# A change to a kernel

A Trainium2 kernel in raw Bass. Each change is traced through the code before it is run; then its result is given, and at the end why.

## The inputs

From the reference program:

~~~python
D_MODEL = 1024
BATCH = 1
SEQ = 256
DEPTH = 2
GRID_W = 64
CTX_LEN = 256
HEAD_DIM = 64
ROPE_FREQS = HEAD_DIM // 4
ROPE_THETA = 10000.0
ATTN_SCALE = HEAD_DIM ** -0.5
NEG_INF = -1e30
Q_BLOCK = 128
WINDOW = 128
A_HEADS = 8
A_KV = 2
W_HEADS = 8
W_KV = 2
HY_WIDTH = 512
HY_SHORT = 3
HY_BANDS = 16
HY_EMB = 1 + 2 * HY_BANDS
HY_HIDDEN = 64
HY_TARGET = 1e-2
HY_FAST_DECAY = 0.3
HY_SLOW_DECAY = 1.5
N_BRANCH = 3
N_GROUPS = 4
EXPERTS_PER_GROUP = 4
N_EXPERTS = N_GROUPS * EXPERTS_PER_GROUP
TOP_K = 2
D_EXPERT = 512
N_MOD = 6
EPS = 1e-6
IN_SPLITS = (A_HEADS * HEAD_DIM, A_KV * HEAD_DIM, A_KV * HEAD_DIM, 3 * HY_WIDTH,
             W_HEADS * HEAD_DIM, W_KV * HEAD_DIM, W_KV * HEAD_DIM, N_BRANCH * D_MODEL)
IN_OFFSETS = tuple(int(o) for o in np.cumsum(IN_SPLITS)[:-1])
D_IN = int(sum(IN_SPLITS))
F32 = jnp.float32
kernel_name = 'hybrid_flow_trunk'
~~~

The reference program's inputs, by name, type and shape:

~~~text
x: float32 [1, 256, 1024]
c: float32 [1, 1024]
ctx: float32 [1, 256, 1024]
c_ctx: float32 [1024]
ada_w: float32 [2, 1024, 6144]
ada_b: float32 [2, 6144]
norm1_g: float32 [2, 1024]
norm2_g: float32 [2, 1024]
w_in: float32 [2, 1024, 6144]
qk_g: float32 [2, 4, 64]
hy_short_w: float32 [2, 3, 1536]
hy_short_b: float32 [2, 1536]
hy_f_w1: float32 [2, 33, 64]
hy_f_b1: float32 [2, 64]
hy_f_freq: float32 [2, 64]
hy_f_w2: float32 [2, 64, 64]
hy_f_b2: float32 [2, 64]
hy_f_w3: float32 [2, 64, 1024]
hy_bias: float32 [2, 512]
sinks: float32 [2, 8]
w_branch: float32 [2, 3, 512, 1024]
w_out: float32 [2, 1024, 1024]
router_g_w: float32 [2, 1024, 4]
router_g_b: float32 [2, 4]
router_e_w: float32 [2, 1024, 16]
router_e_b: float32 [2, 16]
exp_w1: float32 [2, 16, 1024, 512]
exp_w3: float32 [2, 16, 1024, 512]
exp_w2: float32 [2, 16, 512, 1024]
~~~

## The kernel

This version passes the check below. Parts that the changes do not touch are left out, as marked.

~~~python
from contextlib import ExitStack
import numpy as np
import concourse.bass as bass
from concourse import mybir
F32 = mybir.dt.float32
F32R = mybir.dt.float32r
BF16 = mybir.dt.bfloat16
ALU = mybir.AluOpType
ACT = mybir.ActivationFunctionType
AX_X = mybir.AxisListType.X
P = 128
D = 1024
KD = D // P
SEQ = 256
LAYERS = 2
HD = 64
# ... lines 17 to 19 left out
NEXP = 16
NGRP = 4
DE = 512
FE = DE // P
HID = 64
EMB = 33
SLOTS = 3
SLOT = KD * 512
TT = 4
# ... lines 29 to 34 left out
    def link(ins, sem=None, value=None):
        if sem is None:
            count[0] += 1
            sem, value = own, count[0]
        ins.then_inc(sem, 1)
        engine.wait_ge(sem, value)
# ... lines 41 to 48 left out
def attention_steps(l):
    units = attention_units(l)
    steps = []
    for i in range(len(units) + LAG_O + 2):
        if i < len(units):
            steps.append(("S", *units[i]))
        if 0 <= i - LAG_O < len(units):
            steps.append(("O", *units[i - LAG_O]))
        if 0 <= i - LAG_PT < len(units):
            steps.append(("PT", *units[i - LAG_PT]))
        j = i - LAG_O - 2
# ... lines 60 to 75 stand in the diff
        t = turn.get(banks, 0)
        turn[banks] = t + 1
        b = banks[t % len(banks)]
        at[key] = (b, count[b])
        count[b] += 1
    for l in range(LAYERS):
        T = tiles_of(l)
        add((l, "PR"), ALLB)
        if l == 0:
            add((l, "C"), ALLB)
# ... lines 86 to 137 left out
        for k in range(KD):
# ... lines 139 to 142 left out
            for half in range(2):
                add((l, "GB", 1, s, half), ALLB)
        for t in range(T):
            for half in range(2):
# ... lines 147 to 162 stand in the diff
            per[(l, b)] = count[b] - before[b]
            count[b] += (NEXP - 1) * per[(l, b)]
        for i, (t, half) in enumerate(scatters):
            add((l, "SCL", t, half), SC_BANKS[i % 3:i % 3 + 1])
    return at, per
def weight_loads():
    out = []
    for l in range(LAYERS):
        for j in range(12):
            out.append(((l, "ADA", j), (l, "MOD", j)))
        for what in ("QA", "KV", "QW"):
            out.append(((l, what, 0), (l, what, (TT if what == "KV" else tiles_of(l)) - 1)))
# ... lines 175 to 180 left out
        for half in range(2):
# ... lines 182 to 186 left out
def build(nc, x, c, ctx_in, c_ctx, ada_w, ada_b, norm1_g, norm2_g, w_in, qk_g, hy_short_w, hy_short_b, hy_f_w1,
# ... lines 188 to 190 left out
    fill_at, fills_per_expert = plan_fills()
    loads = weight_loads()
    load_no = {key: n for n, (key, _) in enumerate(loads)}
    loaded_at, total = [], [0] * SLOTS
    for n, (key, _) in enumerate(loads):
        total[n % SLOTS] += 32 if key[1] == "KV" else 16
        loaded_at.append(total[n % SLOTS])
    with ExitStack() as stack:
        def sb(name, shape):
            return stack.enter_context(nc.sbuf_tensor(name, shape, F32))
        def sem(name):
            return stack.enter_context(nc.semaphore(name))
        ps = [stack.enter_context(nc.psum_tensor(f"bank{b}", [P, 512], F32)) for b in range(8)]
        X = sb("X", [P, TT, D])
        HT = sb("HT", [P, KD, TT * P])
# ... lines 206 to 215 stand in the diff
        ident = sb("ident", [P, P])
        ones = sb("ones", [P, P])
        ident_b = stack.enter_context(nc.sbuf_tensor("ident_b", [P, P], BF16))
        DF = sb("DF", [P, 2, 6 * P])
# ... lines 220 to 238 left out
        ST = sb("ST", [P, 64])
        HS = sb("HS", [P, 2, 4, HEADS])
        AT = sb("AT", [P, 2, 5, HEADS])
        NMX = sb("NMX", [P, 4])
        CMB = sb("CMB", [P, TT, NEXP])
        CE = sb("CE", [P, TT])
        TRI = sb("TRI", [P, P])
        IOTA = sb("IOTA", [P, P])
        POS = sb("POS", [P, TT, NEXP + 1])
        CMBX = sb("CMBX", [P, TT, NEXP + 1])
        PCOL = sb("PCOL", [P, TT])
        FLAG = stack.enter_context(nc.sbuf_tensor("FLAG", [P, 1], mybir.dt.int32))
        HALF = sb("HALF", [P, 16])
        KS = KSG[:, :].rearrange("p (m n) -> p m n", m=5)
        GB = KSG[:, 0:2 * D].rearrange("p (s d) -> p s d", s=2)
# ... lines 254 to 260 stand in the diff
        DEC = R3[:, 0:2048].rearrange("p (t h n) -> p t h n", t=2, h=2)
        W3 = R3[0:HID, 2048:3072]
        FH = R3[:, 3072:5120].rearrange("p (t h n) -> p t h n", t=2, h=2)
        FAB = R3[:, 5120:7168].rearrange("p (t h n) -> p t h n", t=2, h=2)
        FN = R3[:, 7168:7680]
        Z = R3[0:EMB, 7680:7936]
        FT = R3[0:HID, 7936:9216].rearrange("p (a n) -> p a n", a=5)
        QT = R3[:, 0:4096].rearrange("p (a c n) -> p a c n", a=2, c=4)
        KN = YA[:, :, :].rearrange("p a (b n) -> p (a b) n", b=2)
        KT = R3[:, 4096:5120].rearrange("p (a n) -> p a n", a=2)
        V = R3[:, 5120:6144].rearrange("p (t a n) -> p t a n", t=TT, a=2)
        QN = R3[:, 6144:8192].rearrange("p (t n) -> p t n", t=4)
# ... lines 273 to 285 stand in the diff
        bank_free = [sem(f"bank_free{b}") for b in range(8)]
        slot_loaded = [sem(f"slot_loaded{s}") for s in range(SLOTS)]
        consts_loaded = sem("consts_loaded")
        early_loaded = sem("early_loaded")
# ... lines 290 to 293 left out
        dve_steps = sem("dve_steps")
# ... lines 295 to 318 left out
        logits_ready = sem("logits_ready")
        logits_exp = sem("logits_exp")
        sel_ready = sem("sel_ready")
        places_ready = sem("places_ready")
# ... lines 323 to 328 stand in the diff
        over_free = [[sem(f"over_free{l}_{b}") for b in range(8)] for l in range(LAYERS)]
        over_steps = [sem(f"over_steps{l}") for l in range(LAYERS)]
        over_loaded = [[sem(f"over_loaded{l}_{s}") for s in range(3)] for l in range(LAYERS)]
        experts_done = sem("experts_done")
        def bank(key):
            return ps[fill_at[key][0]]
        def wait_bank(eng, key, more=0):
            b, n = fill_at[key]
            if n:
                eng.wait_ge(bank_free[b], more + n)
        def wait_full(eng, key, more=0):
            b, n = fill_at[key]
            eng.wait_ge(bank_full[b], more + n + 1)
        def wait_read(eng, key, more=0):
            b, n = fill_at[key]
            eng.wait_ge(bank_free[b], more + n + 1)
        def turn(key, e, n):
            return e * fills_per_expert[(key[0], fill_at[key][0])] + n
        def wait_bank_e(eng, key, e):
            b, n = fill_at[key]
            eng.wait_ge(bank_free[b], turn(key, e, n))
        def wait_full_e(eng, key, e, back=0):
            b, n = fill_at[key]
            eng.wait_ge(bank_full[b], turn(key, e, n + 1 - back * fills_per_expert[(key[0], b)]))
        def wait_read_e(eng, key, e, back=0):
            b, n = fill_at[key]
            eng.wait_ge(bank_free[b], turn(key, e, n + 1 - back * fills_per_expert[(key[0], b)]))
# ... lines 356 to 360 left out
        def full(ins, key):
            ins.then_inc(bank_full[fill_at[key][0]], 1)
        def slot_of(key):
            return load_no[key] % SLOTS
        def wait_slot(eng, key, more=0):
            n = load_no[key]
            eng.wait_ge(slot_loaded[n % SLOTS], more + loaded_at[n])
        def slot(key):
            return ring[:, slot_of(key), :]
        def slot_kn(key):
            return slot(key).rearrange("p (k n) -> p k n", k=KD)
# ... lines 372 to 387 left out
        seqs = {}
        for l in range(LAYERS):
            for s in range(tiles_of(l) // 2):
# ... lines 391 to 396 stand in the diff
            return (0 if l == 0 else 2 * T0) + 2 * t + half
        block = stack.enter_context(nc.Block())
        @block.sync
        def _(sp):
# ... lines 401 to 417 left out
            def expert_source(l, what, e):
                w = {"W1": exp_w1, "W3": exp_w3, "W2": exp_w2}[what]
                return w[l, e].rearrange("(k p) n -> p k n", p=P)
            def wait_free(l, n, more=None):
                if n < SLOTS:
                    return
                key, last = loads[n - SLOTS]
                wait_full(sp, last)
            for l in range(LAYERS):
                T = tiles_of(l)
                for n, (key, _) in enumerate(loads):
                    if key[0] != l or key[1] in ("W1", "W3", "W2"):
# ... lines 430 to 439 stand in the diff
                        dst = slot(key).rearrange("p (k a n) -> p k a n", k=KD, a=2)
                        for a in range(2):
                            n0 = 512 + 2304 * a
                            src = w_in[l].rearrange("(k p) n -> p k n", p=P)[:, :, n0:n0 + 256]
                            sp.dma_start(dst[:, :, a, :], src).then_inc(slot_loaded[n % SLOTS], 16)
                        continue
                    kk = 4 if key[1] == "BR" else KD
                    sp.dma_start(slot(key).rearrange("p (k n) -> p k n", k=kk), source(key)) \
                        .then_inc(slot_loaded[n % SLOTS], 16)
                    if key[1:] == ("ADA", 2):
                        if l:
                            wait_full(sp, (l - 1, "SCL", tiles_of(l - 1) - 1, 1))
                        sp.dma_start(Z, k_z).then_inc(filter_loaded, 16)
                        sp.dma_start(W3, hy_f_w3[l]).then_inc(filter_loaded, 16)
                        sp.dma_start(DEC, k_decay.rearrange("(t p) h n -> p t h n", p=P)).then_inc(filter_loaded, 16)
                        if l == 0:
                            sp.dma_start(X[:, 0:2, :], x[0].rearrange("(t p) d -> p t d", p=P)).then_inc(x_loaded, 16)
                            sp.dma_start(X[:, 2:4, :], ctx_in[0].rearrange("(t p) d -> p t d", p=P)).then_inc(x_loaded, 16)
                for what in ("W1", "W3", "W2"):
                    n = load_no[(l, what, 0)]
                    wait_free(l, n)
                    kk = FE if what == "W2" else KD
                    sp.dma_start(slot((l, what, 0)).rearrange("p (k n) -> p k n", k=kk), expert_source(l, what, 0)) \
                        .then_inc(slot_loaded[n % SLOTS], 16)
# ... lines 464 to 470 stand in the diff
                sp.wait_ge(flag_ready, l + 1)
                over = sp.value_load(FLAG[0:1, 0:1], min_val=0, max_val=1)
                with sp.If(over > 0):
                    wait_full_e(sp, (l, "Y", 1), NEXP - 1)
                    for j, what in enumerate(("W1", "W3", "W2")):
                        kk = FE if what == "W2" else KD
                        sp.dma_start(ring[:, j, :].rearrange("p (k n) -> p k n", k=kk), expert_source(l, what, 0)) \
                            .then_inc(over_loaded[l][j], 16)
                    with sp.Fori(1, NEXP) as e:
                        for j, what in enumerate(("W1", "W3", "W2")):
                            b, n, per = over_bank(("Y", T - 1, 1) if what == "W2" else ("H3", FE - 1), T)
                            sp.wait_ge(over_full[l][b], e * per + (n + 1 - per))
# ... lines 483 to 485 left out
                    for key in (("H3", FE - 1), ("Y", T - 1, 1)):
                        b, n, per = over_bank(key, T)
                        sp.wait_ge(over_full[l][b], NEXP * per)
            for t in range(2):
                sp.wait_ge(experts_done, T0 + t + 1)
                sp.dma_start(out[0, t * P:(t + 1) * P, :], X[:, t, :]).then_inc(out_stored, 16)
            sp.wait_ge(out_stored, 32)
        @block.gpsimd
        def _(pool):
# ... lines 495 to 511 left out
            for l in range(LAYERS):
                rms_rows(l, 0)
                for what in ("QA", "KV", "QW"):
                    for t in range(TT if what == "KV" else tiles_of(l)):
                        rms_heads(l, what, t)
                rms_rows(l, 1)
                for t in range(tiles_of(l)):
                    for half in range(2):
                        cols = slice(512 * half, 512 * half + 512)
# ... lines 521 to 526 stand in the diff
            def read(ins, key, more=0):
                b, n = fill_at[key]
                link(ins, bank_free[b], more + n + 1)
            def layer_rows(l):
# ... lines 531 to 569 left out
            for dst, src in early:
                act.dma_start(dst, src).then_inc(early_loaded, 16)
            for dst, src in late:
                act.dma_start(dst, src).then_inc(params_loaded, 16)
            act.wait_ge(early_loaded, 16 * EARLY)
            link(nc.scalar.activation(CR[:, :], CR[:, :], ACT.Silu), cond_ready, 1)
            def norm_squares(l, norm):
                T = TT if not norm else tiles_of(l)
                for t in range(T):
# ... lines 579 to 584 left out
                    if norm and t == 0:
                        wait_full(act, (l, "BR", 2, KD - 1))
                    link(nc.scalar.activation(XN[:, t, :], X[:, t, :], ACT.Square, accum_out=ST[:, t:t + 1]),
                                squares, row_no(l, norm, t) + 1)
            def head_square(l, what, t):
# ... lines 590 to 592 left out
                if what == "KV":
                    b = bank(key)
                    for kind in range(2):
                        link(nc.scalar.copy(V[:, t, kind, :], b[:, 256 * kind + 128:256 * kind + 256]))
                if i >= 2:
                    act.wait_ge(head_sums, i - 1)
                link(nc.scalar.activation(TMP[:, i % 2, :], bank(key)[:, :], ACT.Square), head_squares, i + 1)
            def copy_out(dst, key, src=None):
                wait_full(act, key)
                read(nc.scalar.copy(dst, bank(key)[:, :] if src is None else src), key)
            def copy_gates(l, which):
# ... lines 604 to 609 stand in the diff
                for j in range(12):
                    key = (l, "MOD", j)
                    wait_full(act, key)
                    src = bank(key)[:, 0:4 * WIDE].rearrange("p (m r s) -> p m r s", m=4, s=2)[:, :, 0, :]
                    read(nc.scalar.copy(MOD[:, 4 * j:4 * j + 4, :], src), key)
# ... lines 615 to 673 left out
                for j, b in enumerate((1, 0, 2)):
                    for ch in range(KD):
# ... lines 676 to 678 left out
                        if i >= 0:
                            wait_read(act, (l, "BR", (1, 0, 2)[i // KD], i % KD))
# ... lines 681 to 683 left out
                for t in range(T):
                    for half in range(2):
                        key = (l, "TK", t, half)
                        wait_full(act, key)
                        link(nc.scalar.copy(TOK[0][:, t, 512 * half:512 * half + 512], bank(key)[:, :]),
                             tok_high, tok_no(l, t, half) + 1)
                act.wait_ge(logits_ready, l + 1)
                link(nc.scalar.activation(RT[:, 1, 0:T, 0:5], RT[:, 0, 0:T, 0:5], ACT.Exp), logits_exp, l + 1)
                for t in range(T):
                    for half in range(2):
                        cols = slice(512 * half, 512 * half + 512)
# ... lines 695 to 715 stand in the diff
                        nc.scalar.copy(YP[0][0:C, 512 * half:512 * half + 512], bank(key)[0:C, :]) \
                            .then_inc(y_rounded, 1)
                act.wait_ge(flag_ready, l + 1)
                over = act.value_load(FLAG[0:1, 0:1], min_val=0, max_val=1)
                with act.If(over > 0):
                    with act.Fori(0, NEXP) as e:
                        for i in range(FE):
                            b, n, per = over_bank(("H1", i), T)
                            act.wait_ge(over_full[l][b], e * per + (n + 1))
                            b2, n2, _ = over_bank(("H3", (i - 2) % FE), T)
                            act.wait_ge(over_free[l][b2], e * per + (n2 + 2 - (per if i < 2 else 0)))
                            nc.scalar.activation(TMP[:, i % 2, 0:N], ps[b][:, 0:N], ACT.Silu) \
                                .then_inc(over_free[l][b], 1)
                    act.wait_ge(over_free[l][over_bank(("H3", FE - 1), T)[0]], NEXP * 2 + 1)
        @block.vector
        def _(dve):
            steps = [0]
            link = chained(dve, dve_steps, steps)
            tt, ts, stt = nc.vector.tensor_tensor, nc.vector.tensor_scalar, nc.vector.scalar_tensor_tensor
            def read(ins, key, more=0):
                b, n = fill_at[key]
                link(ins, bank_free[b], more + n + 1)
# ... lines 738 to 754 left out
            def head_sum(l, what, t):
# ... lines 756 to 758 left out
                if what == "KV":
                    sq = sq.rearrange("p (a n) -> p a n", a=2)[:, :, 0:P].rearrange("p a (h d) -> p a h d", d=HD)
                    dst = HS[:, i % 2, 0, 0:4].rearrange("p (a h) -> p a h", a=2)
                    link(nc.vector.memset(HS[:, i % 2, 0, 4:8], 1.0))
                else:
                    sq = sq.rearrange("p (h d) -> p h d", d=HD)
                    dst = HS[:, i % 2, 0, :]
                link(nc.vector.tensor_reduce(dst, sq, AX_X, ALU.add), head_sums, i + 1)
            def head_norm(l, what, t):
# ... lines 768 to 774 left out
                if what == "KV":
                    src = bank(key)[:, :].rearrange("p (a n) -> p a n", a=2)[:, :, 0:P] \
# ... lines 777 to 780 left out
                    dst = KN[:, t, :].rearrange("p (a h d) -> p a h d", a=2, d=HD)
# ... lines 782 to 784 left out
                else:
                    src = bank(key)[:, :].rearrange("p (h d) -> p h d", d=HD)
                    rs = HS[:, i % 2, 2, :].unsqueeze(2).to_broadcast([P, HEADS, HD])
                    mid = TMP[:, 2, :].rearrange("p (h d) -> p h d", d=HD)
                    dst = QN[:, t, :].rearrange("p (r g d) -> p g r d", g=2, d=HD)
# ... lines 790 to 818 left out
            for l in range(LAYERS):
                T = tiles_of(l)
                N = T * P
                wait_full(dve, (l, "PR"))
                read(nc.vector.tensor_copy(PC[:, :], bank((l, "PR"))[:, 0:116]), (l, "PR"))
                if l == 0:
                    wait_full(dve, (l, "C"))
                    read(nc.vector.tensor_copy(CC[:, :], bank((l, "C"))[:, 0:16]), (l, "C"))
# ... lines 827 to 894 left out
                for ch in range(12):
                    key = (l, "U", ch)
                    dve.wait_ge(conv_started, 12 * l + ch + 1)
                    src = bank(key)[:, 0:N].rearrange("p (s n) -> p s n", s=S2)
                    dst = UC[:, ch, 0:N].rearrange("p (s n) -> p s n", s=S2)
# ... lines 900 to 904 left out
                for s in attention_steps(l):
                    if s[0] == "S":
# ... lines 907 to 914 left out
                        if u >= 4:
                            prev = [k for k, v in units.items() if v == u - 4][0]
                            wait_read(dve, (prev[0], "S", *prev[1:]))
# ... lines 918 to 930 left out
                    elif s[0] == "O" and s[3] % 4 == 3:
# ... lines 932 to 945 left out
                        src = bank(key)[:, :].rearrange("p (h a d) -> p h a d", a=2, d=HD)[:, :, kv, :]
# ... lines 947 to 963 left out
                for s in range(T // 2):
                    for ch in range(CH):
                        key = (l, "INV", s, ch)
                        wait_full(dve, key)
                        cols = slice(SEQ * s, SEQ * s + SEQ)
# ... lines 969 to 986 left out
                for t in range(T):
                    for half in range(2):
                        cols = slice(512 * half, 512 * half + 512)
# ... lines 990 to 1035 left out
                for t in range(T):
                    for half in range(2):
                        key = (l, "TK", t, half)
                        cols = slice(512 * half, 512 * half + 512)
                        dve.wait_ge(tok_high, tok_no(l, t, half) + 1)
# ... lines 1041 to 1051 left out
                C = CAP[l]
# ... lines 1053 to 1059 left out
                link(ts(rk, rank, 1.0, None, ALU.add))
                link(nc.vector.tensor_reduce(ST[:, 40:41], bank(key)[:, T * WIDE:T * WIDE + NEXP], AX_X, ALU.max))
                read(ts(far, rank, float(C), None, ALU.is_ge), key)
                link(tt(rk, rk, sel, ALU.mult))
                link(ts(POS[:, 0:T, 0:NEXP], rk, -1.0, None, ALU.add))
                link(tt(CMB[:, 0:T, :], CMB[:, 0:T, :], far, ALU.mult))
                link(ts(FLAG[:, :], ST[:, 40:41], float(C), None, ALU.is_gt), flag_ready, l + 1)
                link(nc.vector.memset(FACC[:, 0:T, :], 0.0))
                for part in YP:
                    link(ts(part, FACC[:, 0, :], 0.0, None, ALU.add))
                link(ts(STB[:, 0:N], FACC[:, 0, 0:N], 0.0, None, ALU.add))
                places = (NEXP + 1) * l
                for t in range(T):
                    ins = ts(S[:, t, 0:C], IOTA[:, 0:C], POS[:, t, 0:1], None, ALU.is_equal)
                    if t < T - 1:
# ... lines 1075 to 1082 stand in the diff
                    wait_full_e(dve, (l, "ST"), e)
# ... lines 1084 to 1110 stand in the diff
                wait_read_e(dve, (l, "Y", 1), NEXP - 1)
                link(nc.vector.tensor_copy(CE[:, 0:T], CMBX[:, 0:T, NEXP]))
                for t in range(T):
                    for half in range(2):
                        key = (l, "SCL", t, half)
                        wait_full(dve, key)
                        cols = slice(512 * half, 512 * half + 512)
                        read(stt(FACC[:, t, cols], bank(key)[:, :], CE[:, t:t + 1], FACC[:, t, cols],
                                 ALU.mult, ALU.add), key)
                over = dve.value_load(FLAG[0:1, 0:1], min_val=0, max_val=1)
                with dve.If(over > 0):
                    for b in range(8):
                        dve.sem_inc(over_free[l][b], 1)
                    with dve.Fori(0, NEXP) as e:
# ... lines 1125 to 1135 left out
                        for t in range(T):
                            for half in range(2):
                                b, n, per = over_bank(("Y", t, half), T)
                                dve.wait_ge(over_full[l][b], e * per + (n + 1))
                                cols = slice(512 * half, 512 * half + 512)
# ... lines 1141 to 1150 left out
        def _(pe):
            mm = nc.tensor.matmul
            def product(key, dst, pairs):
                for i, (a, b) in enumerate(pairs):
                    ins = mm(dst, a, b, start=(i == 0), stop=(i == len(pairs) - 1))
                return ins
# ... lines 1157 to 1224 left out
            for l in range(LAYERS):
                T = tiles_of(l)
                N = T * P
# ... lines 1228 to 1235 left out
                wait_read(pe, (0, "C"))
# ... lines 1237 to 1251 left out
                wait_read(pe, (l, "N1", KD - 1))
# ... lines 1253 to 1283 left out
                for s in attention_steps(l):
                    if s[0] == "S":
# ... lines 1286 to 1289 left out
                        k0, nk = keys_of(t)[0], len(keys_of(t))
# ... lines 1291 to 1293 left out
                    elif s[0] == "PT":
# ... lines 1295 to 1297 left out
                        wait_read(pe, (l, "S", kind, t, h))
# ... lines 1299 to 1374 left out
                pe.wait_ge(merged, KD * l + KD)
# ... lines 1376 to 1385 left out
                wait_read(pe, (l, "N2", KD - 1))
# ... lines 1387 to 1393 left out
                C = CAP[l]
# ... lines 1395 to 1409 left out
                full(product(key, bank(key)[:, T * WIDE:(T + 1) * WIDE], [(ones[:, :], sel[:, u]) for u in range(T)]),
                     key)
                def gather(key):
                    for q in range(4):
                        k = 4 * key[2] + q
                        ins = product(key, bank(key)[:, q * C:(q + 1) * C],
                                      [(part[:, t, k * P:(k + 1) * P], S[:, t, 0:C]) for part in TOK
                                       for t in range(T)])
                    full(ins, key)
                def scatter(key):
                    _, _, t, half = key
                    full(product(key, bank(key)[:, :], [(STB[0:C, t * P:(t + 1) * P],
# ... lines 1422 to 1465 stand in the diff
                    for half in range(2):
                        wait_bank(pe, (l, "SCL", t, half))
                        scatter((l, "SCL", t, half))
                pe.wait_ge(flag_ready, l + 1)
                over = pe.value_load(FLAG[0:1, 0:1], min_val=0, max_val=1)
                with pe.If(over > 0):
                    with pe.Fori(0, NEXP) as e:
                        for j in range(2):
                            pe.wait_ge(over_loaded[l][j], e * 16 + 16)
                        for i in range(FE):
                            for j, what in enumerate(("H1", "H3")):
# ... lines 1477 to 1479 left out
                                product(None, ps[b][:, 0:N], [(w[:, k, i * P:(i + 1) * P], HT[:, k, 0:N])
                                                              for k in range(KD)]).then_inc(over_full[l][b], 1)
                        pe.wait_ge(over_loaded[l][2], e * 16 + 16)
                        w2 = ring[:, 2, :].rearrange("p (k n) -> p k n", k=FE)
# ... lines 1484 to 1486 left out
                        for t in range(T):
                            for half in range(2):
                                b, n, per = over_bank(("Y", t, half), T)
                                pe.wait_ge(over_free[l][b], e * per + (n + 1))
                                product(None, ps[b][:, :],
                                        [(GH[:, k, t * P:(t + 1) * P], w2[:, k, 512 * half:512 * half + 512])
                                         for k in range(FE)]).then_inc(over_full[l][b], 1)
# ... lines 1494 to 1497 left out
def constants():
# ... lines 1499 to 1513 left out
    pos = (np.arange(n) / (n - 1)).astype(np.float32)
# ... lines 1515 to 1528 left out
    first = np.concatenate([np.arange(4, 0, -1), np.arange(16, 0, -1)])
# ... lines 1530 to 1535 left out
def kernel(**inputs):
# ... lines 1537 to 1542 left out
    for name, a in data.items():
        arrays[f"in_{name}"] = a
        args.append(nc.dram_tensor(f"in_{name}", a.shape, mybir.dt.from_np(a.dtype), kind="ExternalInput").ap())
    args.append(nc.dram_tensor("out_0", (1, SEQ, D), F32, kind="ExternalOutput").ap())
# ... lines 1547 to 1549 left out
~~~

## The check

Each version is built for the chip and then run in the instruction-level simulator with its race detector on. The run must end, and the outputs must be finite and agree with the reference within bounds. A version can fail by a data race, a semaphore race, a deadlock, NaN or inf, wrong values, a read of memory that it has not written, or a refusal by the build. The simulator fills memory that was never written with NaN and refuses most reads of bytes that still belong to an earlier tile.

## Change 1, to the kernel above

~~~diff
--- before.py
+++ after.py
@@ -60,16 +60,27 @@
         if 0 <= j < len(units) and units[j][2] == HEADS - 1:
             steps.append(("YAT", *units[j][:2]))
     return steps
-R3_COLS = 9216
-PARTS_COLS = 2 * D + TT * P
+CHUNK = 512
+CHUNKS = 3 * SLOT // CHUNK
+BUFS = 4
 ALLB = tuple(range(8))
 CAP = (112, 96)
+PARTS_COLS = 2 * (D + (KD + FE) * max(CAP) + BUFS * CHUNK) + TT * P
 FILTER_BANKS = tuple(range(6))
 MOD_BANKS = (6, 7)
 FILTER_SLOTS = (3, 5, 7, 9, 11)
 WIDE = 96
 SC_BANKS = (7, 5, 6)
 OVER_AT = {(what, i): (2 * w + i % 2, i // 2) for w, what in enumerate(("H1", "H3")) for i in range(FE)}
+def by_pool(c):
+    return c % BUFS == BUFS - 1
+def split_count(c):
+    p = (c + 1) // BUFS
+    return c + 1 - p, p
+ENDS = {CHUNKS // 3 - 1: ("H1",), 2 * CHUNKS // 3 - 1: ("H3",), CHUNKS - 2: ("Y", 0), CHUNKS - 1: ("Y", 1)}
+USED = CHUNKS - len(ENDS)
+def used_count(c):
+    return len([i for i in range(c + 1) if i not in ENDS])
 def plan_fills():
     at, count, turn, per = {}, [0] * 8, {}, {}
     def add(key, banks):
@@ -147,16 +158,16 @@
                 add((l, "TK", t, half), ALLB)
         add((l, "RANK"), ALLB)
         scatters = [(t, half) for t in range(T) for half in range(2)]
-        for half in range(2):
-            add((l, "GA0", half), (3 + half,))
+        add((l, "GA0", 0), (3,))
         before = list(count)
+        add((l, "GA", 1), (4,))
         add((l, "ST"), (2,))
         add((l, "H1"), (0,))
         add((l, "H3"), (1,))
         for i, (t, half) in enumerate(scatters):
             add((l, "SC", t, half), SC_BANKS[i % 3:i % 3 + 1])
-        for half in range(2):
-            add((l, "GA", half), (3 + half,))
+        add((l, "GA", 0), (3,))
+        add((l, "GT"), (2,))
         for half in range(2):
             add((l, "Y", half), (5 + half,))
         for b in range(8):
@@ -206,10 +217,9 @@
         ring = sb("ring", [P, SLOTS, SLOT])
         R1 = sb("R1", [P, 12 * 512])
         R2 = sb("R2", [P, TT * D])
-        with nc.sbuf_tensor("R3", [P, R3_COLS], F32) as R3:
+        with nc.sbuf_tensor("R3", [P, PARTS_COLS], F32) as R3:
             pass
         parts_r = stack.enter_context(nc.sbuf_tensor("parts_r", [P, PARTS_COLS], F32R))
-        sb("R3_rest", [P, R3_COLS - PARTS_COLS])
         KSG = sb("KSG", [P, 5 * HW])
         YA = sb("YA", [P, 2, 512])
         TMP = sb("TMP", [P, 4, 512])
@@ -254,7 +264,6 @@
         UC = R1[:, :].rearrange("p (c n) -> p c n", c=12)
         MT = R1[:, 2048:6144].rearrange("p (k n) -> p k n", k=KD)
         GH = R1[:, 0:2048].rearrange("p (f n) -> p f n", f=FE)
-        GM = [R1[:, 2048:2048 + 4 * c] for c in CAP]
         XN = R2[:, :].rearrange("p (t d) -> p t d", t=TT)
         YT = R2[:, :].rearrange("p (a c n) -> p a c n", a=2, c=CH)
         FACC = R2[:, :].rearrange("p (t d) -> p t d", t=TT)
@@ -273,13 +282,20 @@
         PB = R3[:, 6144:7680].rearrange("p (t n) -> p t n", t=3)
         PTB = R3[:, 7680:9216].rearrange("p (t n) -> p t n", t=3)
         RT = R3[:, 8448:9216].rearrange("p (a t n) -> p a t n", a=12, t=TT)
-        S = R3[:, 2560:2816].bitcast(BF16).rearrange("p (t n) -> p t n", t=TT)
-        XG = R3[:, 2816:3840].rearrange("p (k n) -> p k n", k=KD)
+        S = YA[:, 0, 0:256].bitcast(BF16).rearrange("p (t n) -> p t n", t=TT)
         YP = [parts_r[:, p * D:(p + 1) * D] for p in range(2)]
         STB = parts_r[:, 2 * D:2 * D + TT * P]
-        TOK = [a.bitcast(BF16).rearrange("p (t d) -> p t d", t=TT)
-               for a in (R3[:, 3840:5888], R3[:, 5888:7936], R1[:, 0:2048])]
-        TOKR = R1[:, 2048:6144].rearrange("p (t d) -> p t d", t=TT)
+        pos, XGP, GTP = 2 * D + TT * P, [], []
+        for p in range(2):
+            XGP.append(parts_r[:, pos:pos + KD * max(CAP)].rearrange("p (k n) -> p k n", k=KD))
+            pos += KD * max(CAP)
+        for p in range(2):
+            GTP.append(parts_r[:, pos:pos + FE * max(CAP)].rearrange("p (k n) -> p k n", k=FE))
+            pos += FE * max(CAP)
+        WP = parts_r[:, pos:PARTS_COLS].rearrange("p (b a n) -> p b a n", b=BUFS, a=2)
+        GM = TMP[:, 1, :]
+        TOK = [R1[:, 2048 * i:2048 * i + 2048].bitcast(BF16).rearrange("p (t d) -> p t d", t=TT) for i in range(3)]
+        TOKR = R2[:, :].rearrange("p (t d) -> p t d", t=TT)
         VT = R3[:, 0:2048].rearrange("p (t n) -> p t n", t=TT)
         YS = R3[:, 2048:6144].rearrange("p (s f n) -> p s f n", s=2, f=4)
         bank_full = [sem(f"bank_full{b}") for b in range(8)]
@@ -323,6 +339,12 @@
         tok_high = sem("tok_high")
         tok_mid = sem("tok_mid")
         tok_low = sem("tok_low")
+        chunk_high = sem("chunk_high")
+        chunk_low = sem("chunk_low")
+        chunk_low_pool = sem("chunk_low_pool")
+        chunk_used = sem("chunk_used")
+        x_rounded = sem("x_rounded")
+        g_rounded = sem("g_rounded")
         y_rounded = sem("y_rounded")
         flag_ready = sem("flag_ready")
         over_full = [[sem(f"over_full{l}_{b}") for b in range(8)] for l in range(LAYERS)]
@@ -391,6 +413,19 @@
                 seqs[(l, s)] = len(seqs)
         def row_no(l, norm, t):
             return (0 if l == 0 else TT + T0) + (TT if norm else 0) + t
+        def chunk_source(l, c):
+            what = ("W1", "W3", "W2")[c // 8]
+            return slot((l, what, 0))[:, CHUNK * (c % 8):CHUNK * (c % 8) + CHUNK]
+        def split_low(nc_engine, l, c):
+            src, b = chunk_source(l, c), c % BUFS
+            return nc_engine.tensor_tensor(WP[:, b, 1, :], src, WP[:, b, 0, :].bitcast(F32), ALU.subtract)
+        def wait_split(eng, l, c, e, back=0):
+            d, p = split_count(CHUNKS - 1)
+            dc, pc = split_count(c)
+            if dc:
+                eng.wait_ge(chunk_low, e * d + (d * (NEXP * l - back) + dc))
+            if pc:
+                eng.wait_ge(chunk_low_pool, e * p + (p * (NEXP * l - back) + pc))
         def tok_no(l, t, half):
             return (0 if l == 0 else 2 * T0) + 2 * t + half
         def residual_no(l, half, t):
@@ -430,10 +465,7 @@
                         continue
                     if n >= SLOTS and loads[n - SLOTS][1] is None and loads[n - SLOTS][0][1] in ("W1", "W3", "W2"):
                         pk = loads[n - SLOTS][0]
-                        if pk[1] == "W2":
-                            wait_full_e(sp, (pk[0], "Y", 1), NEXP - 1)
-                        else:
-                            wait_full_e(sp, (pk[0], "H1" if pk[1] == "W1" else "H3"), NEXP - 1)
+                        wait_split(sp, pk[0], {"W1": 7, "W3": 15, "W2": 23}[pk[1]], NEXP - 1)
                     else:
                         wait_free(l, n)
                     if key[1] == "KV":
@@ -464,7 +496,7 @@
                 with sp.Fori(1, NEXP) as e:
                     for what in ("W1", "W3", "W2"):
                         n = load_no[(l, what, 0)]
-                        wait_full_e(sp, (l, *{"W1": ("H1",), "W3": ("H3",), "W2": ("Y", 1)}[what]), e, back=1)
+                        wait_split(sp, l, {"W1": 7, "W3": 15, "W2": 23}[what], e, back=1)
                         kk = FE if what == "W2" else KD
                         sp.dma_start(slot((l, what, 0)).rearrange("p (k n) -> p k n", k=kk),
                                      expert_source(l, what, e)).then_inc(slot_loaded[n % SLOTS], 16)
@@ -521,6 +553,10 @@
                         pool.wait_ge(tok_mid, tok_no(l, t, half) + 1)
                         link(nc.gpsimd.tensor_tensor(TOK[2][:, t, cols], TOKR[:, t, cols], TOK[1][:, t, cols],
                                                      ALU.subtract), tok_low, tok_no(l, t, half) + 1)
+                with pool.Fori(0, NEXP) as e:
+                    for c in range(BUFS - 1, CHUNKS, BUFS):
+                        pool.wait_ge(chunk_high, e * CHUNKS + (CHUNKS * NEXP * l + c + 1))
+                        split_low(nc.gpsimd, l, c).then_inc(chunk_low_pool, 1)
         @block.scalar
         def _(act):
             link = chained(act, act_steps, [0])
@@ -604,6 +640,7 @@
                 for s in range(tiles_of(l) // 2):
                     for half in range(2):
                         copy_out(GB[:, s, 512 * half:512 * half + 512], (l, "GB", which, s, half))
+            act.sem_inc(chunk_used, 1)
             for l in range(LAYERS):
                 T = tiles_of(l)
                 N = T * P
@@ -695,21 +732,46 @@
                         wait_read(act, (l, "TK", t, half))
                         link(nc.scalar.copy(TOK[1][:, t, cols], TOKR[:, t, cols]), tok_mid, tok_no(l, t, half) + 1)
                 C = CAP[l]
-                for half in range(2):
-                    key = (l, "GA0", half)
-                    copy_out(XG[:, 4 * half:4 * half + 4, 0:C], key,
-                             bank(key)[:, 0:4 * C].rearrange("p (k n) -> p k n", k=4))
+                key = (l, "GA0", 0)
+                wait_full(act, key)
+                nx, ny = (2 * NEXP + 1) * l, 2 * NEXP * l
+                link(nc.scalar.copy(XGP[0][:, 0:4, 0:C], bank(key)[:, 0:4 * C].rearrange("p (k n) -> p k n", k=4)),
+                     x_rounded, nx + 1)
+                def high(c, e):
+                    if c % 8 == 0:
+                        wait_slot(act, (l, ("W1", "W3", "W2")[c // 8], 0), e * 16)
+                    before = (c - BUFS) % CHUNKS
+                    back = int(c < BUFS)
+                    if before in ENDS:
+                        wait_full_e(act, (l, *ENDS[before]), e, back=back)
+                    elif back:
+                        act.wait_ge(chunk_used, e * USED + (USED * NEXP * l + 1))
+                    else:
+                        act.wait_ge(chunk_used, e * USED + (USED * NEXP * l + 1 + used_count(before)))
+                    nc.scalar.copy(WP[:, c % BUFS, 0, :], chunk_source(l, c)).then_inc(chunk_high, 1)
+                def round_rows(half, e):
+                    key = (l, "GA", half)
+                    wait_full_e(act, key, e)
+                    nc.scalar.copy(XGP[0][:, 4 * half:4 * half + 4, 0:C],
+                                   bank(key)[:, 0:4 * C].rearrange("p (k n) -> p k n", k=4)).then_inc(x_rounded, 1)
+                act.wait_ge(flag_ready, l + 1)
                 with act.Fori(0, NEXP) as e:
-                    wait_full_e(act, (l, "H1"), e)
-                    wait_read_e(act, (l, "H3"), e, back=1)
-                    nc.scalar.activation(TMP[:, 0, 0:4 * C], bank((l, "H1"))[:, 0:4 * C], ACT.Silu) \
-                        .then_inc(bank_free[fill_at[(l, "H1")][0]], 1)
-                    for half in range(2):
-                        key = (l, "GA", half)
-                        wait_full_e(act, key, e)
-                        nc.scalar.copy(XG[:, 4 * half:4 * half + 4, 0:C],
-                                       bank(key)[:, 0:4 * C].rearrange("p (k n) -> p k n", k=4)) \
-                            .then_inc(bank_free[fill_at[key][0]], 1)
+                    for chunk in range(CHUNKS):
+                        high(chunk, e)
+                        if chunk == 1:
+                            round_rows(1, e)
+                        if chunk == 11:
+                            wait_full_e(act, (l, "H1"), e)
+                            wait_read_e(act, (l, "H3"), e, back=1)
+                            nc.scalar.activation(TMP[0:C, 0, :], bank((l, "H1"))[0:C, :], ACT.Silu) \
+                                .then_inc(bank_free[fill_at[(l, "H1")][0]], 1)
+                        if chunk == 19:
+                            round_rows(0, e)
+                            key = (l, "GT")
+                            wait_full_e(act, key, e)
+                            nc.scalar.copy(GTP[0][:, :, 0:C],
+                                           bank(key)[:, 0:4 * C].rearrange("p (k n) -> p k n", k=4)) \
+                                .then_inc(g_rounded, 1)
                     for half in range(2):
                         key = (l, "Y", half)
                         wait_full_e(act, key, e)
@@ -1075,8 +1137,23 @@
                         link(ins)
                     else:
                         link(ins, places_ready, places + 1)
+                nx, ny = (2 * NEXP + 1) * l, 2 * NEXP * l
+                def rows_low(key, n):
+                    k0 = 4 * key[2]
+                    dve.wait_ge(x_rounded, n)
+                    return tt(XGP[1][:, k0:k0 + 4, 0:C], bank(key)[:, 0:4 * C].rearrange("p (k n) -> p k n", k=4),
+                              XGP[0][:, k0:k0 + 4, 0:C].bitcast(F32), ALU.subtract)
+                def low(c, e):
+                    dve.wait_ge(chunk_high, e * CHUNKS + (CHUNKS * NEXP * l + c + 1))
+                    split_low(nc.vector, l, c).then_inc(chunk_low, 1)
+                read(rows_low((l, "GA0", 0), nx + 1), (l, "GA0", 0))
                 base = steps[0]
                 with dve.Fori(0, NEXP) as e:
+                    low(0, e)
+                    low(1, e)
+                    key = (l, "GA", 1)
+                    rows_low(key, 2 * e + (nx + 2)).then_inc(bank_free[fill_at[key][0]], 1)
+                    low(2, e)
                     nc.vector.tensor_copy(PCOL[:, 0:T], POS[:, 0:T, bass.ds(e + 1, 1)].rearrange("p t a -> p (t a)")) \
                         .then_inc(dve_steps, 1)
                     dve.wait_ge(dve_steps, 2 * e + (base + 1))
@@ -1084,27 +1161,46 @@
                     for t in range(T):
                         ins = ts(S[:, t, 0:C], IOTA[:, 0:C], PCOL[:, t:t + 1], None, ALU.is_equal)
                     ins.then_inc(places_ready, 1)
-                    key = (l, "H3")
-                    wait_full_e(dve, key, e)
-                    wait_read_e(dve, (l, "H1"), e)
-                    tt(GM[l], TMP[:, 0, 0:4 * C], bank(key)[:, 0:4 * C], ALU.mult) \
-                        .then_inc(bank_free[fill_at[key][0]], 1)
                     nc.vector.tensor_copy(CE[:, 0:T], CMBX[:, 0:T, bass.ds(e, 1)].rearrange("p t a -> p (t a)")) \
                         .then_inc(dve_steps, 1)
                     dve.wait_ge(dve_steps, 2 * e + (base + 2))
-                    for t in range(T):
-                        for half in range(2):
-                            key = (l, "SC", t, half)
+                    scatters = [(t, half) for t in range(T) for half in range(2)]
+                    for c in range(BUFS, CHUNKS):
+                        if not by_pool(c):
+                            low(c, e)
+                        if c % 2 and (c - 3) // 2 < len(scatters):
+                            t, half = scatters[(c - 3) // 2]
+                            if c == BUFS + 1:
+                                turns = ((0, 0), (t, half))
+                            else:
+                                turns = ((t, half),)
+                            for t, half in turns:
+                                key = (l, "SC", t, half)
+                                wait_full_e(dve, key, e)
+                                cols = slice(512 * half, 512 * half + 512)
+                                stt(FACC[:, t, cols], bank(key)[:, :], CE[:, t:t + 1], FACC[:, t, cols],
+                                    ALU.mult, ALU.add).then_inc(bank_free[fill_at[key][0]], 1)
+                        if c == 17:
+                            key = (l, "ST")
+                            wait_full_e(dve, (l, "SC", T - 1, 1), e)
+                            nc.vector.tensor_copy(STB[0:C, 0:N], bank(key)[0:C, 0:N]) \
+                                .then_inc(bank_free[fill_at[key][0]], 1)
+                            key = (l, "H3")
                             wait_full_e(dve, key, e)
-                            cols = slice(512 * half, 512 * half + 512)
-                            stt(FACC[:, t, cols], bank(key)[:, :], CE[:, t:t + 1], FACC[:, t, cols],
-                                ALU.mult, ALU.add).then_inc(bank_free[fill_at[key][0]], 1)
-                    key = (l, "ST")
-                    nc.vector.tensor_copy(STB[0:C, 0:N], bank(key)[0:C, 0:N]).then_inc(bank_free[fill_at[key][0]], 1)
+                            wait_read_e(dve, (l, "H1"), e)
+                            tt(GM[0:C, :], TMP[0:C, 0, :], bank(key)[0:C, :], ALU.mult) \
+                                .then_inc(bank_free[fill_at[key][0]], 1)
+                        if c == 19:
+                            key = (l, "GA", 0)
+                            rows_low(key, 2 * e + (nx + 3)).then_inc(bank_free[fill_at[key][0]], 1)
+                            key = (l, "GT")
+                            dve.wait_ge(g_rounded, e + (NEXP * l + 1))
+                            tt(GTP[1][:, :, 0:C], bank(key)[:, 0:4 * C].rearrange("p (k n) -> p k n", k=4),
+                               GTP[0][:, :, 0:C].bitcast(F32), ALU.subtract).then_inc(bank_free[fill_at[key][0]], 1)
                     for half in range(2):
                         key = (l, "Y", half)
                         cols = slice(512 * half, 512 * half + 512)
-                        dve.wait_ge(y_rounded, 2 * e + (2 * NEXP * l + half + 1))
+                        dve.wait_ge(y_rounded, 2 * e + (ny + half + 1))
                         tt(YP[1][0:C, cols], bank(key)[0:C, :], YP[0][0:C, cols].bitcast(F32), ALU.subtract) \
                             .then_inc(bank_free[fill_at[key][0]], 1)
                 steps[0] = base + 2 * NEXP
@@ -1422,44 +1518,66 @@
                                                          part[0:C, 512 * half:512 * half + 512]) for part in YP]), key)
                 pe.wait_ge(places_ready, (NEXP + 1) * l + 1)
                 pe.wait_ge(tok_low, tok_no(l, T - 1, 1) + 1)
-                for half in range(2):
-                    wait_bank(pe, (l, "GA0", half))
-                    gather((l, "GA0", half))
+                wait_bank(pe, (l, "GA0", 0))
+                gather((l, "GA0", 0))
+                def three(dst, a, b, first, last):
+                    for i, (p, q) in enumerate(((0, 0), (1, 0), (0, 1))):
+                        ins = mm(dst, a[p], b[:, q, :], start=(first and i == 0), stop=(last and i == 2))
+                    return ins
                 with pe.Fori(0, NEXP) as e:
+                    pe.wait_ge(places_ready, e + ((NEXP + 1) * l + 1))
+                    wait_bank_e(pe, (l, "GA", 1), e)
+                    gather((l, "GA", 1))
                     key = (l, "ST")
                     wait_bank_e(pe, key, e)
                     for t in range(T):
                         ins = mm(bank(key)[0:C, t * P:(t + 1) * P], S[:, t, 0:C], ident_b[:, :], start=True, stop=True)
                     full(ins, key)
-                    wait_read_e(pe, (l, "GA", 1), e, back=1)
-                    for what, lk in (("H1", "W1"), ("H3", "W3")):
-                        key = (l, what)
-                        wait_slot(pe, (l, lk, 0), e * 16)
-                        w = slot_kn((l, lk, 0))
-                        wait_bank_e(pe, key, e)
-                        for i in range(FE):
-                            ins = product(key, bank(key)[:, i * C:(i + 1) * C],
-                                          [(w[:, k, i * P:(i + 1) * P], XG[:, k, 0:C]) for k in range(KD)])
-                        full(ins, key)
-                    wait_read_e(pe, (l, "Y", 1), e, back=1)
-                    wait_read_e(pe, (l, "ST"), e, back=1)
-                    for t in range(T):
-                        for half in range(2):
-                            wait_bank_e(pe, (l, "SC", t, half), e)
-                            scatter((l, "SC", t, half))
-                    pe.wait_ge(places_ready, e + ((NEXP + 1) * l + 2))
-                    for half in range(2):
-                        wait_bank_e(pe, (l, "GA", half), e)
-                        gather((l, "GA", half))
-                    wait_slot(pe, (l, "W2", 0), e * 16)
-                    w2 = slot((l, "W2", 0)).rearrange("p (k n) -> p k n", k=FE)
-                    wait_read_e(pe, (l, "H3"), e)
-                    gm = GM[l].rearrange("p (f n) -> p f n", f=FE)
-                    for half in range(2):
-                        key = (l, "Y", half)
-                        wait_bank_e(pe, key, e)
-                        full(product(key, bank(key)[0:C, :], [(gm[:, k, :], w2[:, k, 512 * half:512 * half + 512])
-                                                              for k in range(FE)]), key)
+                    wait_read_e(pe, (l, "GA", 0), e, back=1)
+                    for c in range(CHUNKS):
+                        k = c % 8
+                        if c < 16:
+                            key, first, last = (l, "H1" if c < 8 else "H3"), k == 0, k == 7
+                            if c == 4:
+                                wait_read_e(pe, (l, "GA", 1), e)
+                            a = [XGP[p][:, k, 0:C] for p in range(2)]
+                        else:
+                            key, k = (l, "Y", k % 2), k // 2
+                            first, last = k == 0, k == FE - 1
+                            if c == 16:
+                                wait_read_e(pe, (l, "GT"), e)
+                            a = [GTP[p][:, k, 0:C] for p in range(2)]
+                        if first:
+                            wait_bank_e(pe, key, e)
+                        d, n = split_count(c)
+                        dn, pn = split_count(CHUNKS - 1)
+                        if by_pool(c):
+                            pe.wait_ge(chunk_low_pool, e * pn + (pn * NEXP * l + n))
+                        else:
+                            pe.wait_ge(chunk_low, e * dn + (dn * NEXP * l + d))
+                        ins = three(bank(key)[0:C, :], a, WP[:, c % BUFS], first, last)
+                        if last:
+                            full(ins, key)
+                        else:
+                            ins.then_inc(chunk_used, 1)
+                        if c == 1:
+                            wait_read_e(pe, (l, "Y", 1), e, back=1)
+                            wait_read_e(pe, (l, "GT"), e, back=1)
+                        if c % 2 and c // 2 < 2 * T:
+                            sc = (l, "SC", c // 4, c // 2 % 2)
+                            wait_bank_e(pe, sc, e)
+                            scatter(sc)
+                        if c == 15:
+                            pe.wait_ge(places_ready, e + ((NEXP + 1) * l + 2))
+                            wait_bank_e(pe, (l, "GA", 0), e)
+                            gather((l, "GA", 0))
+                            key = (l, "GT")
+                            wait_read_e(pe, (l, "H3"), e)
+                            wait_bank_e(pe, key, e)
+                            for i in range(FE):
+                                ins = mm(bank(key)[:, i * C:(i + 1) * C], GM[0:C, i * P:(i + 1) * P],
+                                         ident[0:C, 0:C], start=True, stop=True)
+                            full(ins, key)
                 wait_read_e(pe, (l, "Y", 1), NEXP - 1)
                 wait_read_e(pe, (l, "ST"), NEXP - 1)
                 for t in range(T):
~~~

### Trace

1. The diff, hunk by hunk.
 - Constants: `PARTS_COLS` grows, and `CHUNK`, `BUFS`, `by_pool`, `split_count`, `ENDS`, `used_count` are new.
 - `plan_fills`: GA0 becomes one fill on bank 3; (GA,1) on bank 4 moves ahead of ST; GT joins ST on bank 2.
 - Allocation: R3 and `parts_r` get one size; `R3_rest` goes.
 - Views: GM moves to `TMP[:, 1, :]`, S to `YA[:, 0, 0:256]`, TOK to R1, TOKR from R1 to R2; XGP, GTP, WP are new in `parts_r`.
 - Semaphores: chunk_high, chunk_low, chunk_low_pool, chunk_used, x_rounded, g_rounded.
 - Helpers: `chunk_source`, `split_low`, `wait_split`.
 - sync: slot reuse waits on splits rather than on matmuls.
 - gpsimd: a loop of low parts for every fourth chunk.
 - scalar: initial `sem_inc`, `high`, `round_rows`, GT copy.
 - vector: `low`, `rows_low`, reordered scatter, ST, H3 and GT work.
 - tensor: three-product chunk loop, GT transposes.

2. Space. 2*(1024 + 12*112 + 4*512) + 512 = 9344 columns against 9216, so 512 bytes per partition more. That growth is small. Old R3 views end at 9216 and still fit.

3. Layout: YP 0:2048, STB 2048:2560, XGP 2560:4352, GTP 4352:5248, WP 5248:9344. Does WP buffer 3 (8320:9344) trample RT (8448:9216)? ScalarE runs `act.wait_ge(flag_ready, l + 1)` before its loop. The FLAG instruction follows, in the chained vector stream, the POS and CMB updates that use RT views. The rank matmul reading `sel` precedes them. The printed lines close this.

4. Bank plan. Bank 2 per expert has ST and GT, so 2 fills; banks 3 and 4 have one GA each. For e=0, `wait_read_e(pe, (l, "GA", 0), e, back=1)` asks for n+1-1 frees on bank 3, which is the GA0 read. (GA,1) is rounded before chunk 4 by `wait_read_e(pe, (l, "GA", 1), e)`. These counts agree.

5. Chunk counts. CHUNKS = 3*4096/512 = 24. `split_count(23)` = (18, 6). ENDS = {7, 15, 22, 23}, USED = 20. At e=0, l=0, high(0) needs chunk_used >= 1, given by the `sem_inc`; high(4) needs 1+used_count(0) = 2, chunk 0 done; high(11) waits for H1 full from chunk 7. At e=1, high(0) needs 21, meaning all 20 of the first trip; high(2) and high(3) wait for the Y fills. At e=15, l=1 the bases are 300 and 320 and follow the same pattern. Overwrites of WP therefore come after PE has used the chunk, which itself came after the low part was written.

6. Could the loop deadlock? DVE low(0), low(1), then `rows_low` needs x_rounded nx+2, from ScalarE after chunk 1 and the PE gather that opens the trip. PE scatter 0 follows chunk 1, and DVE takes scatters 0 and 1 at c=5. Scatter 3 reuses bank 7 after chunk 7, when scatter 0 is already read. For T=4 DVE ends with scatter 7 at c=17; for T=2 with scatter 3 at c=11. PE's GT transposes wait for the H3 read at DVE's c=17; that needs high(17), which needs chunk 13. PE chunk 16 needs the GT read at DVE's c=19, after low(18), whose high(18) needs chunk 14. ScalarE's high(20) comes after its GT copy. No cycle appears.

7. S and its readers. DVE rewrites S for e+1 after `wait_full_e(dve, (l, "ST"), e)`. On PE the (GA,1) gather comes before ST, and the Trainium skill's TensorE page says matmuls complete in program order, so both readers of S are done. The (GA,0) gather waits for places_ready +2.

8. Operands. WP, XGP and GTP are float32r, read back through `.bitcast(F32)` as YP is; GPSIMD touches only SBUF in `split_low`. GPSIMD has no PSUM operand. x_rounded advances by 2*16+1 = 33 per layer and matches `nx`.

9. Slot reuse. sync waits for low parts 7, 15 and 23; a low part also implies its high part, since it waits for chunk_high. The bytes are free when the DMA starts.

10. TOKR in R2. FACC is the same view of the same bytes: `FACC = R2[:, :].rearrange("p (t d) -> p t d", t=TT)` and now `TOKR = R2[:, :].rearrange(...)`. Before, TOKR lay in R1 and never met FACC. Readers of TOKR: ScalarE `nc.scalar.copy(TOK[1][:, t, cols], TOKR[:, t, cols])` raising tok_mid, and GPSIMD `tensor_tensor(TOK[2][:, t, cols], TOKR[:, t, cols], TOK[1][:, t, cols], ALU.subtract)` raising tok_low. Next writer of those bytes: DVE `link(nc.vector.memset(FACC[:, 0:T, :], 0.0))`, after the FLAG step.

11. Does anything hold the memset until tok_low is complete? The DVE link waits only for DVE's own steps. Its other inputs are the RANK bank and the logits exp. ScalarE issues Exp ahead of the TOK[1] copies, so logits_exp says nothing about them. PE's printed `pe.wait_ge(tok_low, tok_no(l, T - 1, 1) + 1)` stands after the RANK product and before GA0, so RANK full does not carry it. FLAG and memset come before GA0 in DVE order, since places_ready, which GA0 needs, is raised only after the memset. No wait on tok_mid or tok_low is added to DVE in any hunk.

12. Could a left-out DVE line between the TK loop and `C = CAP[l]` wait for tok_low? Those lines are not printed. Under the old layout nothing DVE wrote before GA0 in the printed lines overlapped TOKR: FACC was R2, YP and STB were R3 below 2560, S was 2560:2816. GM, which did share R1 with TOKR, is written only after H3, ordered through PE's tok_low wait. So the former layout gave no need for it.

13. Timing. With T=4 there are 8 subtractions of 512 columns on GPSIMD, each following ScalarE's copy; between its last TOKR write and the memset DVE has, among others, the rank and flag steps. The memset can zero rows still to be read, making TOK[1] and TOK[2] partly zero. The remaining R1 reuse, TOK over UC and MT, comes after the projection and N2 transposes and shows no such gap.

14. Weighing. The chunk pipeline holds in its counts and order. The fault met first is the TOKR/FACC overlap: a DVE write against ScalarE and GPSIMD reads of R2 with no printed ordering. The race detector should report it in layer 0, before any output comparison could show lost precision. The doubt left is the unprinted DVE lines.

Verdict before the run: it fails with a data race (chance of passing: 20 in 100).

### Result

The version failed with a data race.

~~~text
RaceCondition: Single-core race (core 0)
WRITE(R2) without proper synchronization with prior op READ(R2) which is Pool instruction #48, but this WRITE is only synchronized with Pool instructions through #47.
Prior Instruction I-452 :  PL TensorTensor wait:S[tok_mid]>=1 out=[dt.bfloat16@R1_set+8192:[[12288, 128], [1, 512]]] in=[dt.float32@R2_set:[[4096, 128], [1, 512]], dt.bfloat16@R1_set+4096:[[12288, 128], [1, 512]]] op=AluOpType.subtract  update:S[tok_low]++1
Current Instruction I-3756 : DVE Memset wait:S[flag_ready]>=1 out=[dt.float32@R2_set:[[4096, 128], [1, 4096]]] mode=Const constant=0  update:S[dve_steps]++1
~~~

## Trying a fix

Steps 10 and 11 found it. I-452 is the Pool subtraction for t=0, half=0, with wait tok_mid>=1, reading R2_set as TOKR; I-3756 is the FACC memset over 4096 columns. DVE's order covers Pool only through #47, while the read is #48.

~~~diff
--- before.py
+++ after.py
@@ -1127,4 +1127,5 @@
                 link(tt(CMB[:, 0:T, :], CMB[:, 0:T, :], far, ALU.mult))
                 link(ts(FLAG[:, :], ST[:, 40:41], float(C), None, ALU.is_gt), flag_ready, l + 1)
+                dve.wait_ge(tok_low, tok_no(l, T - 1, 1) + 1)
                 link(nc.vector.memset(FACC[:, 0:T, :], 0.0))
                 for part in YP:
~~~

The new wait covers every Pool read of TOKR, and the ScalarE reads too, since each subtraction follows tok_mid. The counts are 8 in layer 0 and 12 in layer 1. TOKR, logits_ready and the TK frees that those readers need come earlier in DVE order, so no cycle is added. Bank, chunk and rounding counts recount consistently. A second fault hidden behind this one, in the new chunk loop or an unprinted view, is the main doubt. Chance of passing: 77 in 100.

The patched version passed the check.

The patched version passed, which confirms the missing edge; it was not run on a chip. The patch cures the fault with the whole change kept. It gives up the overlap of Pool's last subtractions with DVE's zeroing and first `S` tiles. The forecast's placing of the `TOKR` writes, `logits_ready` and the TK frees in DVE order rests on left-out lines.

## Why change 1 failed

The Trainium skill's architecture page gives the rule: the engines run in parallel and only semaphores order them. A wait on PE for Pool's result therefore orders nothing on DVE unless DVE's write depends on that wait. Before the change `TOKR` lay in R1 and `FACC` in R2, so separate memory protected the memset. A chip would be exposed to the same overwrite; not run.

The trace in hindsight. The verdict was right. Steps 10 and 11 decided it.

Step 6 is false in "for T=2 with scatter 3 at c=11": (9 - 3) // 2 = 3, so c=9; c=11 gives index 4, outside the four scatters. The absence of a cycle is unaffected.

Step 13 is false in "making TOK[1] and TOK[2] partly zero" for the reported pair: once `TOK[1]` is copied, a zeroed `TOKR` gives `TOK[2]` = -`TOK[1]`. Both become zero only if the memset precedes the copy.

Step 12's doubt is settled: the left-out DVE lines do not order the memset after the Pool reads. Step 3's closure on RT leaned on views that are not printed; the patched version's pass shows no race there.

To carry over. When a view moves onto another buffer, list every access to that buffer's other views. Check that each one is ordered, directly or through a chain of waits, against every access to the moved view on the same bytes where at least one of the two writes. A wait held by a different engine (here PE) does not protect the write unless the writer depends on it.
